# A change to a kernel

A Trainium2 kernel in raw Bass. Each change is traced through the code before it is run; then its result is given, and at the end why.

## The inputs

From the reference program:

~~~python
D_MODEL = 2048
BATCH = 1
SEQ = 256
DEPTH = 1
SSD_EXPAND = 2
SSD_D_INNER = SSD_EXPAND * D_MODEL
SSD_HEAD_DIM = 64
SSD_N_HEADS = SSD_D_INNER // SSD_HEAD_DIM
SSD_N_GROUPS = 8
SSD_D_STATE = 128
SSD_CONV_WIDTH = 4
SSD_CHUNK = 128
SSD_XBC = SSD_D_INNER + 2 * SSD_N_GROUPS * SSD_D_STATE
ATTN_HEAD_DIM = 64
ATTN_N_Q_HEADS = D_MODEL // ATTN_HEAD_DIM
ATTN_N_KV_HEADS = ATTN_N_Q_HEADS // 8
ATTN_Q_WIDTH = ATTN_N_Q_HEADS * ATTN_HEAD_DIM
ATTN_KV_WIDTH = ATTN_N_KV_HEADS * ATTN_HEAD_DIM
ATTN_WINDOW = 128
ROPE_THETA = 10000.0
FFN_HIDDEN = 5632
DEEPNORM_ALPHA = (2 * DEPTH) ** 0.25
DEEPNORM_BETA = (8 * DEPTH) ** -0.25
LN_EPS = 1e-5
RMS_EPS = 1e-5
PROJ_SIZES = (SSD_D_INNER, SSD_XBC, SSD_N_HEADS, ATTN_Q_WIDTH, ATTN_KV_WIDTH, ATTN_KV_WIDTH, D_MODEL, D_MODEL)
PROJ_SPLITS = tuple(int(s) for s in np.cumsum(PROJ_SIZES)[:-1])
PROJ_WIDTH = int(sum(PROJ_SIZES))
kernel_name = 'hybrid_ssd_swa_sink_macaron_deepnorm'
~~~

The reference program's inputs, by name, type and shape:

~~~text
x: float32 [1, 256, 2048]
positions: int32 [1, 256]
ffn1_w_gate: float32 [1, 2048, 5632]
ffn1_w_up: float32 [1, 2048, 5632]
ffn1_w_down: float32 [1, 5632, 2048]
ln1_g: float32 [1, 2048]
ln1_b: float32 [1, 2048]
w_in: float32 [1, 2048, 16960]
conv_w: float32 [1, 4, 6144]
conv_b: float32 [1, 6144]
dt_bias: float32 [1, 64]
a_log: float32 [1, 64]
d_skip: float32 [1, 64]
ssd_norm_g: float32 [1, 4096]
w_ssd_o: float32 [1, 4096, 2048]
attn_sinks: float32 [1, 32]
w_attn_o: float32 [1, 2048, 2048]
w_out: float32 [1, 2048, 2048]
ln2_g: float32 [1, 2048]
ln2_b: float32 [1, 2048]
ffn2_w_gate: float32 [1, 2048, 5632]
ffn2_w_up: float32 [1, 2048, 5632]
ffn2_w_down: float32 [1, 5632, 2048]
ln3_g: float32 [1, 2048]
ln3_b: float32 [1, 2048]
~~~

## The kernel

This version passes the check below. Parts that the changes do not touch are left out, as marked.

~~~python
from contextlib import ExitStack
import numpy as np
import concourse.bass as bass
from concourse import mybir
F32 = mybir.dt.float32
F32R = mybir.dt.float32r
I32 = mybir.dt.int32
ALU = mybir.AluOpType
ACT = mybir.ActivationFunctionType
AX = mybir.AxisListType
P = 128
SEQ = 256
TOK = SEQ // P
D = 2048
KD = D // P
F = 5632
KF = F // P
W = 512
NC_D = D // W
# ... lines 20 to 22 left out
HEADS = 64
HD = 64
GROUPS = 8
HPG = HEADS // GROUPS
TPG = W // P
NS = 128
XBC = DI + 2 * GROUPS * NS
# ... lines 30 to 32 left out
KVH = 4
QPK = QH // KVH
# ... lines 35 to 43 left out
DT0 = X0 + XBC
Q0 = DT0 + HEADS
K0 = Q0 + D
V0 = K0 + KVH * HD
GS0 = V0 + KVH * HD
# ... lines 49 to 52 left out
LAST_UNIT = [(0, 1), (2,), (3,), (4,), (5,), (6, 7), (8,), (9,), (10,), (11,), (12, 13), (14, 15), (), (), (), ()]
EARLY = 3
EARLY_V = 1
HALVED = 3
CHUNK_READY = (3, 4, 6, 8)
LAND = 4
SPLIT = 4
# ... lines 60 to 66 stand in the diff
    "merge": (NC_D, [(8, 0), (16, 1)]),
    "out": (1, [(8, 0), (8, 1), (8, 0), (8, 1)]),
    "up2": (NC_F, [(8, 0), (8, 1)]),
    "down2": (2, [(22, 0), (22, 1)]),
}
LN_USES = [(f"t{u}", u % 4) for u in range(8)]
SPARE = {
# ... lines 74 to 77 left out
    "attn": (KVH, [("qa", 0), ("qb", 1)] + [(f"s{h}", h % 4) for h in range(QPK)]
# ... lines 79 to 91 left out
    base, at = {}, 0
# ... lines 93 to 100 left out
def loads(phase, i, l):
    base, per = SLABS[phase]
    n = base // LAND + i * (per // LAND) + l // LAND + 1
    double = 8 // LAND
    if base > SLABS["ssd"][0]:
        n = n + GROUPS * double
    if phase == "ssd":
        n = n + i * (2 * double) + sum(m % 24 // 8 == 1 for m in range(l % LAND, l + 1, LAND))
# ... lines 109 to 111 left out
    at = 0
# ... lines 113 to 121 left out
    at = 0
# ... lines 123 to 128 left out
    at = 0
# ... lines 130 to 138 left out
        self.i, self.per, self.first, self.k = i, per, first, 0
# ... lines 140 to 160 left out
def build_decoder_layer(nc, x, positions, ffn1_w_gate, ffn1_w_up, ffn1_w_down, ln1_g, ln1_b, w_in, conv_w, conv_b,
# ... lines 162 to 170 left out
    win, wso, wao, wou = tiles(w_in), tiles(w_ssd_o), tiles(w_attn_o), tiles(w_out)
# ... lines 172 to 176 left out
    with ctx:
        land = sb("land", [P, LAND, 2, W])
        w_hi = sb("w_hi", [P, SPLIT, 2, W], F32R)
        w_lo = sb("w_lo", [P, SPLIT, 2, W], F32R)
# ... lines 181 to 188 left out
        K = 1024
        a_hi = placed("a_hi", [P, KD, SEQ], F32R, 96 * K)
        a_lo = placed("a_lo", [P, KD, SEQ], F32R, 112 * K)
# ... lines 192 to 250 left out
        acc = ctx.enter_context(nc.psum_tensor("acc", [P, 4, W], F32))
        spare = ctx.enter_context(nc.psum_tensor("spare", [P, 4, W], F32))
        landed = [sem(f"landed{r}") for r in range(LAND)]
        high = sem("high")
        rest = sem("rest")
# ... lines 256 to 302 left out
        resid_in = sem("resid_in")
        kept_out = sem("kept_out")
        stored = sem("stored")
        block = ctx.enter_context(nc.Block())
        @block.sync
        def _(sp):
            def load(phase, i, l, *sources, width=W):
                n = slab_no(phase, i, l)
                if not (phase == "up1" and isinstance(i, int) and n < LAND):
                    if (phase, l + 1) in SHARED_WAITS:
                        sp.wait_ge(rest, n - LAND + 2)
                    elif (phase, l) not in SHARED_WAITS:
                        sp.wait_ge(rest, n - LAND + 1)
                part = width // len(sources)
                for k, src in enumerate(sources):
                    sp.dma_start(land[:, l % LAND, :, k * part:(k + 1) * part], src).then_inc(landed[l % LAND], 16)
            def up(f, phase, i, x_before={}):
                for l in range(16):
                    if l in x_before:
                        first_x(x_before[l])
                    k = 2 * (l % 8)
                    load(phase, i, l, ffn_w[f][l // 8][:, k:k + 2, bass.ds(i * W, W)])
            def down(f, phase):
                with sp.Fori(0, 2) as j:
                    for l in range(44):
                        c, k = l // 22, 2 * (l % 22)
                        load(phase, j, l, ffn_w[f][2][:, k:k + 2, bass.ds(j * 2 * W + c * W, W)])
            def first_x(c):
                sp.dma_start(resid[:, :, c * W:(c + 1) * W], x_view[:, :, c * W:(c + 1) * W]).then_inc(x_in[c], 16)
            first_x(0)
            up(1, "up1", 0, {1: 1, 3: 2, 5: 3})
# ... lines 334 to 345 stand in the diff
                    load("attn", j, l, win[:, k:k + 2, bass.ds(j * W + (Q0 if l < 8 else GA0), W)])
            for j in range(2):
                for l, (c, slab) in enumerate(ATTN_O_ORDER[j]):
                    at = (2 * j + c) * W
                    load("attn_o", j, l, wao[:, 2 * slab:2 * slab + 2, at:at + W])
            with sp.Fori(0, GROUPS // 2) as i:
                for s in range(2):
                    for l in range(24):
                        k = 2 * (l % 8)
                        if l // 8 == 1:
                            load("ssd", i, s * 24 + l, *(win[:, k:k + 2, bass.ds(i * 2 * NS + (c + s * NS), NS)]
                                                         for c in (B0, C0)), width=2 * NS)
                        else:
                            c = (X0 if l < 8 else Z0) + s * W
                            load("ssd", i, s * 24 + l, win[:, k:k + 2, bass.ds(i * 2 * W + c, W)])
            with sp.Fori(0, NC_D) as i:
                for l in range(24):
                    if l < 8:
                        load("merge", i, l, win[:, 2 * l:2 * l + 2, bass.ds(i * W + GS0, W)])
                    else:
                        k = 2 * (l - 8)
                        load("merge", i, l, wso[:, k:k + 2, bass.ds(i * W, W)])
            for l in range(32):
                c, k = l // 8, 2 * (l % 8)
                load("out", 0, l, wou[:, k:k + 2, c * W:(c + 1) * W])
            with sp.Fori(0, NC_F) as i:
                up(2, "up2", i)
            down(2, "down2")
            sp.wait_ge(stored, 16 * TOK * NC_D)
        @block.gpsimd
        def _(pool):
# ... lines 377 to 400 left out
            for src, q, r in ((conv_w[0, 0:2, :].rearrange("j (t p) -> (j t) p", p=P), 0, 0),
# ... lines 402 to 408 left out
                pool.dma_start(par[r:r + src.shape[0], q, :], src).then_inc(par_in, 16)
# ... lines 410 to 418 left out
            def reciprocal_root(dst, src, n=TOK):
                ch.link(pool.tensor_tensor(dst, src, eps[:, :].to_broadcast([P, n]), ALU.add))
# ... lines 421 to 434 left out
            with pool.Fori(0, KVH) as j:
# ... lines 436 to 461 left out
            def ssd(i, first):
                for s in range(2):
# ... lines 464 to 474 left out
                    for t in range(TOK):
                        m = seg[:, s, :, t * P:(t + 1) * P]
                        pool.tensor_tensor(m, m, grp_d[:, s, t, :].unsqueeze(2).to_broadcast([P, HPG, P]),
                                           ALU.subtract).then_inc(apart, 1)
# ... lines 479 to 504 left out
        def _(pe):
# ... lines 506 to 523 left out
            def slab(phase, i, c, s, a, b, width=W, at=None):
# ... lines 525 to 532 left out
                pe.wait_ge(rest, slab_no(phase, i, l) + 1)
                for k in range(2):
                    first, last = s == 0 and k == 0, s == n_slabs - 1 and k == 1
                    for t in range(TOK):
                        to = acc[:, 2 * pair + t, 0:width]
                        rows_hi = a[:, 2 * s + k, t * P:(t + 1) * P]
                        rows_lo = b[:, 2 * s + k, t * P:(t + 1) * P]
                        hi, lo = w_hi[:, l % SPLIT, k, 0:width], w_lo[:, l % SPLIT, k, 0:width]
                        pe.matmul(to, rows_hi, hi, start=first, stop=False)
                        pe.matmul(to, rows_hi, lo, start=False, stop=False)
                        mm = pe.matmul(to, rows_lo, hi, start=False, stop=last)
                mm.then_inc(used, 1)
            def last_slabs(phase, i, c, a, b):
# ... lines 546 to 549 left out
                for t in range(TOK):
                    for s in tail:
                        l = before + s
                        if t == 0:
                            pe.wait_ge(rest, slab_no(phase, i, l) + 1)
                        for k in range(2):
                            to = acc[:, 2 * pair + t, :]
                            rows_hi = a[:, 2 * s + k, t * P:(t + 1) * P]
                            rows_lo = b[:, 2 * s + k, t * P:(t + 1) * P]
                            hi, lo = w_hi[:, l % SPLIT, k, :], w_lo[:, l % SPLIT, k, :]
                            pe.matmul(to, rows_hi, hi, start=False, stop=False)
                            pe.matmul(to, rows_hi, lo, start=False, stop=False)
                            mm = pe.matmul(to, rows_lo, hi, start=False, stop=s == n_slabs - 1 and k == 1)
                        if t == 1:
                            mm.then_inc(used, 1)
                        elif s == n_slabs - 1:
                            mm.then_inc(half, 1)
# ... lines 567 to 589 left out
            def up(phase, i, first, ln, x_no):
                for l in range(16):
# ... lines 592 to 602 left out
                    slab(phase, i, l // 8, l % 8, a_hi, a_lo)
# ... lines 604 to 630 left out
            def slab_of_heads(s):
                l = PHASES["kvdt"][1][0][0] + s
                pair, use = acc_use("kvdt", 0, 1)
                if s == 0:
# ... lines 635 to 648 stand in the diff
                    slab("kvdt", 0, 0, l, a_hi, a_lo)
                else:
                    slab_of_heads(l - 8)
                if l + 4 < 8:
                    ln_turn("ln1", l + 4, 0)
            def scores(j, heads):
                if 0 in heads:
# ... lines 656 to 658 left out
                for h in heads:
# ... lines 660 to 665 left out
            def turn_probs(j, heads):
                for h in heads:
# ... lines 668 to 672 left out
            def weighted(j):
# ... lines 674 to 682 left out
                for h in range(QPK):
                    to = spare[:, bank, h * HD:(h + 1) * HD]
                    pe.matmul(to, pT[:, h, P:2 * P], v_j[:, 0, :], start=True, stop=False)
                    last = pe.matmul(to, pT[:, h, 2 * P:3 * P], v_j[:, 1, :], start=False, stop=True)
                last.then_inc(bank_in[bank], 1)
            def attn_tail(j, at):
                if at == 0:
                    scores(j, (4, 5))
                if at == 1:
                    scores(j, (6, 7))
                if 5 <= at <= 8:
                    turn_probs(j, (2 * (at - 5), 2 * (at - 5) + 1))
                if at == 10:
                    weighted(j)
                if at == 13:
                    wait_bank("attn", j, "o0")
                    wait_bank("attn", j, "o1")
                    turn_rows("attn", j, ("oa", "ob"), o_tok)
            def attn(j, first):
                for l in range(16):
                    if first and l == 1:
                        pe.wait_ge(k_rotated, 1)
                        for b, what in enumerate(("ka", "kb")):
                            bank = free_bank("prep", 0, what)
                            for k in range(2):
                                for t in range(TOK):
                                    src = k_rot[:, t, 2 * b + k, :, :].rearrange("p a d -> p (a d)")
                                    last = turn(bank, k * SEQ + t * P, src)
                            last.then_inc(bank_in[bank], 1)
                    if first and l == 2:
                        pair, use = acc_use("kvdt", 0, 1)
                        pe.wait_ge(acc_out[pair], use + 1)
                        bank = free_bank("prep", 0, "raw")
                        for t in range(TOK):
                            last = turn(bank, t * HEADS, rows_sb[:, t * P:(t + 1) * P], HEADS)
# ... lines 718 to 720 left out
                    if not first:
                        attn_tail(j - 1, l)
# ... lines 723 to 729 left out
                    slab("attn", j, l // 8, l % 8, a_hi, a_lo)
            def decays_cumulated():
# ... lines 732 to 735 left out
                for t in range(TOK):
                    pe.matmul(spare[:, bank, t * HEADS:(t + 1) * HEADS], upper[:, :], adt[:, t, :],
                              start=True, stop=True)
                pe.matmul(spare[:, bank, 2 * HEADS:3 * HEADS], ones[:, :], adt[:, 0, :], start=True, stop=True
# ... lines 740 to 748 left out
            wait_bank("attn", KVH - 2, "oa")
            wait_bank("attn", KVH - 2, "ob")
            for j in range(2):
                for l, (c, k) in enumerate(ATTN_O_ORDER[j]):
                    for at in LAST_UNIT[l] if j == 0 else ():
                        attn_tail(KVH - 1, at)
                    if j == 0 and l == 12:
                        wait_bank("attn", KVH - 1, "oa")
                        wait_bank("attn", KVH - 1, "ob")
# ... lines 758 to 795 left out
            def ssd(i, first):
                for s in range(2):
                    g = i * 2 + s
                    for l in range(24):
# ... lines 800 to 820 left out
                        slab("ssd", i, c, l % 8, a_hi, a_lo, 2 * NS if c % 3 == 1 else W)
# ... lines 822 to 827 left out
            def merge(i, first):
                for l in range(24):
# ... lines 830 to 837 left out
                    if l < 8:
                        slab("merge", i, 0, l, a_hi, a_lo)
# ... lines 840 to 852 left out
                slab("out", 0, l // 8, l % 8, o_hi, o_lo)
            last_slabs("out", 0, 3, o_hi, o_lo)
            ffn(2, "ln2", TOK * NC_D)
        @block.scalar
        def _(act):
            ch = Chain(act, s_seq)
            def split(phase, i, l, width=W):
                n = slab_no(phase, i, l)
                act.wait_ge(landed[l % LAND], loads(phase, i, l) * 16)
                if not (isinstance(n, int) and n < SPLIT):
                    act.wait_ge(used, n - SPLIT + 1)
                act.activation(w_hi[:, l % SPLIT, :, 0:width], land[:, l % LAND, :, 0:width], ACT.Copy
                               ).then_inc(high, 1)
            def bank_ready(phase, u, what):
                bank, use = spare_use(phase, u, what)
                act.wait_ge(bank_in[bank], use + 1)
                return bank
            def read_bank(phase, u, what):
# ... lines 871 to 879 left out
            def high_tiles(phase, u, names, dst, k0, scale=1.0):
                for b, what in enumerate(names):
                    bank = bank_ready(phase, u, what)
                    act.activation(dst[:, bass.ds(k0 + 2 * b, 2), :], two_tiles(bank), ACT.Copy, scale=scale
                                   ).then_inc(tile_hi, 1)
            def ln_tile(phase, u, cols):
                bank = bank_ready(phase, 0, f"t{u}")
                if cols is None:
                    act.activation(a_hi[:, 2 * u:2 * u + 2, :], two_tiles(bank), ACT.Copy).then_inc(tile_hi, 1)
                    return
                for k in range(2):
                    last = act.activation(a_hi[:, 2 * u + k, :], two_tiles(bank)[:, k, :], ACT.Identity,
# ... lines 892 to 902 left out
            def up(phase, i, first, ln, cols):
                for l in range(16):
# ... lines 905 to 918 left out
                    if not (phase == "up2" and first and l < EARLY):
                        split(phase, i, l)
            def ffn(f, ln, cols):
# ... lines 922 to 925 left out
                for j in range(2):
                    for l in range(44):
                        if j == 0 and l == 6:
                            high_tiles(phase, NC_F - 1, ("ga", "gb"), g_hi, (NC_F - 1) * 4)
                        split(f"down{f}", j, l)
            ffn(1, "xT", None)
            for l in range(EARLY):
                split("kvdt", 0, l)
# ... lines 934 to 947 stand in the diff
                    act.activation(soft[:, 32 + 2 * h:40 + 2 * h], soft[:, 32 + 2 * h:40 + 2 * h], ACT.Exp)
                for b, (c0, c1) in enumerate(((0, P), (P, 3 * P))):
                    col = 2 * h + b
# ... lines 951 to 953 left out
            def attn_tail(j, at):
                if at == 2:
                    pair, gate = acc_ready("attn", j, 1)
                    act.activation(gate_a[:, :, bass.ds(j * W, W)], gate, ACT.Tanh, scale=0.5
                                   ).then_inc(acc_out[pair], 1)
                if 5 <= at <= 8:
                    exp_head(j, 2 * (at - 5))
                    exp_head(j, 2 * (at - 5) + 1)
                if at == 14:
                    high_tiles("attn", j, ("oa", "ob"), o_hi, j * 4)
            def attn(j, first):
                for l in range(16):
                    if not first:
                        attn_tail(j - 1, l)
                    if first and l == 2:
                        pair, steps = acc_ready("kvdt", 0, 1)
                        act.activation(rows_sb[:, :], steps[0:HEADS, 0, 0:SEQ], ACT.Copy).then_inc(acc_out[pair], 1)
# ... lines 971 to 975 left out
                    if first and l == 3:
                        for b, what in enumerate(("ka", "kb")):
                            bank = bank_ready("prep", 0, what)
                            act.activation(kT[:, 2 * b:2 * b + 2, :], two_tiles(bank), ACT.Copy
                                           ).then_inc(bank_out[bank], 1)
                    if first and l == 12:
                        bank = bank_ready("prep", 0, "rows")
                        act.activation(rows_sb[:, :], spare[0:HEADS, bank, 0:SEQ], ACT.Copy
# ... lines 984 to 987 left out
                    if first and l == 13:
# ... lines 989 to 991 left out
                        act.activation(spl[:, 0, 0:HEADS], spl[:, 0, 0:HEADS], ACT.Exp)
                        act.activation(vec_d[:, :, 5, :], vec_d[:, :, 1, :], ACT.Exp).then_inc(dec_s, 1)
                    if l == 13:
                        for b, what in enumerate(("qa", "qb")):
                            bank = bank_ready("attn", j, what)
                            act.activation(qT[:, 2 * b:2 * b + 2, :], two_tiles(bank), ACT.Copy
                                           ).then_inc(bank_out[bank], 1)
                    split("attn", j, l)
            attn(0, True)
            act.wait_ge(kept_out, 16 * NC_D)
            with act.Fori(1, KVH) as j:
# ... lines 1003 to 1011 stand in the diff
                act.wait_ge(bank_in[bank], use + 1)
                act.activation(sz[:, :, :], z, ACT.Silu).then_inc(acc_out[pair], 1)
            def ssd_tail(i, s, g, at):
                if at == 0:
                    for t in range(TOK):
                        bank = bank_ready("ssd", g, f"x{t}")
                        act.activation(xs[:, t, :], spare[:, bank, :], ACT.Copy).then_inc(bank_out[bank], 1)
                if at == 5:
                    bank = bank_ready("ssd", g, "cb")
                    act.activation(b_tok[:, :], spare[:, bank, 0:P], ACT.Copy).then_inc(b_out, 1)
# ... lines 1022 to 1026 left out
                if at == 9:
                    bank = bank_ready("ssd", g, "st")
                    act.activation(state[:, :], spare[:, bank, :], ACT.Copy).then_inc(bank_out[bank], 1)
# ... lines 1030 to 1035 left out
                if at == 16:
                    act.wait_ge(rms_p, g + 1)
                    for t in range(TOK):
                        last = act.activation(sz[:, t, :], sz[:, t, :], ACT.Copy, scale=rms[:, t:t + 1])
                    last.then_inc(scaled, 1)
                if at == 18:
                    for b, what in enumerate(("ya", "yb")):
                        bank = bank_ready("ssd", g, what)
                        for k in range(2):
                            ct = 2 * b + k
                            last = act.activation(y_hi[:, bass.ds(g * TPG + ct, 1), :], two_tiles(bank)[:, k:k + 1, :],
                                                  ACT.Copy, scale=grp_c[:, s, 30 + ct:31 + ct])
# ... lines 1048 to 1054 left out
                last.then_inc(taps, 1)
            def ssd(i, first):
                for s in range(2):
                    g = i * 2 + s
# ... lines 1059 to 1066 stand in the diff
                        if l == 11:
                            pair, x_acc = acc_ready("ssd", i, 3 * s)
                            if not (first and s == 0):
                                bank_ready("ssd", g - 1, "bc")
                            act.activation(u_tok[:, :, :], x_acc, ACT.Copy).then_inc(acc_out[pair], 1)
# ... lines 1072 to 1075 left out
                        if l == 20:
                            pair, bc = acc_ready("ssd", i, 3 * s + 1)
                            bank_ready("ssd", g, "xb")
                            act.activation(u_tok[:, :, 0:2 * NS], bc[:, :, 0:2 * NS], ACT.Copy
# ... lines 1080 to 1086 left out
                        split("ssd", i, s * 24 + l, W if l // 8 != 1 else 2 * NS)
# ... lines 1088 to 1092 left out
            def merge(i, first):
                for l in range(24):
# ... lines 1095 to 1105 left out
                    split("merge", i, l)
# ... lines 1107 to 1109 left out
            for l in range(32):
                if l == 5:
                    merge_high(NC_D - 1)
                split("out", 0, l)
            for l in range(EARLY):
                split("up2", 0, l)
            ffn(2, "ln2", 2)
            for t in range(TOK):
                act.wait_ge(ln_x, 2 * TOK * NC_D + t + 1)
                for c in range(NC_D):
                    part = resid[:, t, c * W:(c + 1) * W]
                    act.activation(part, part, ACT.Identity, scale=rstd[:, t:t + 1], bias=shift[:, t:t + 1]
                                   ).then_inc(normed, 1)
            for k in range(2 * NC_D):
                t, c = k // NC_D, k % NC_D
                act.wait_ge(biased, k + 1)
                act.dma_start(out_view[:, t, c * W:(c + 1) * W], resid[:, t, c * W:(c + 1) * W]).then_inc(stored, 16)
        @block.vector
        def _(dve):
            ch = Chain(dve, v_seq)
            def split(phase, i, l, width=W):
                dve.wait_ge(high, slab_no(phase, i, l) + 1)
                dve.tensor_tensor(w_lo[:, l % SPLIT, :, 0:width], land[:, l % LAND, :, 0:width],
                                  w_hi[:, l % SPLIT, :, 0:width].bitcast(F32), ALU.subtract).then_inc(rest, 1)
            def bank_ready(phase, u, what):
                bank, use = spare_use(phase, u, what)
                dve.wait_ge(bank_in[bank], use + 1)
                return bank
            def read_done(phase, u, what):
                bank, use = spare_use(phase, u, what)
                dve.wait_ge(bank_out[bank], use + 1)
# ... lines 1141 to 1147 left out
            def rest_tiles(phase, u, names, hi, lo, k0, scale=1.0):
                for b, what in enumerate(names):
# ... lines 1150 to 1152 left out
                    dve.scalar_tensor_tensor(out=lo[:, at, :], in0=two_tiles(bank), scalar=scale,
                                             in1=hi[:, at, :].bitcast(F32), op0=ALU.mult, op1=ALU.subtract
                                             ).then_inc(bank_out[bank], 1)
            def ln_tile(phase, u, cols):
# ... lines 1157 to 1160 left out
                if cols is None:
                    dve.tensor_tensor(a_lo[:, at, :], two_tiles(bank), a_hi[:, at, :].bitcast(F32), ALU.subtract
# ... lines 1163 to 1170 left out
                dve.tensor_tensor(a_lo[:, at, :], h, a_hi[:, at, :].bitcast(F32), ALU.subtract
# ... lines 1172 to 1178 left out
            def evacuate(phase, i, cc, c, scale):
                pair, product = acc_ready(phase, i, cc)
                part = resid[:, :, bass.ds(c * W, W)]
                dve.scalar_tensor_tensor(out=part, in0=product, scalar=scale, in1=part, op0=ALU.mult, op1=ALU.add
# ... lines 1183 to 1186 left out
            def prepare_rows(fills, c):
                part = resid[:, :, bass.ds(c * W, W)]
# ... lines 1189 to 1191 left out
                ch.link(dve.scalar_tensor_tensor(out=part, in0=part, scalar=ALPHA, in1=gain, op0=ALU.mult,
                                                 op1=ALU.mult))
                ch.link(dve.scalar_tensor_tensor(out=part, in0=bias, scalar=ALPHA, in1=part, op0=ALU.mult,
                                                 op1=ALU.add))
            def evacuate_half(phase, i, cc, scale, t, no):
                pair = PHASES[phase][1][cc][1]
                part = resid[:, t, (NC_D - 1) * W:]
# ... lines 1199 to 1202 left out
                moved = dve.scalar_tensor_tensor(out=part, in0=acc[:, 2 * pair + t, :], scalar=scale, in1=part,
# ... lines 1204 to 1210 left out
                ch.link(dve.bn_stats(stats[:, t, NC_D - 1, :], part))
                dve.bn_aggr(mv[:, t, :], stats[:, t, :, :].rearrange("p c n -> p (c n)")).then_inc(ln_v, 1)
            def ln_part(t, c):
                part = resid[:, t, c * W:(c + 1) * W]
                dve.tensor_scalar(part, part, mv[:, t, 0:1], rstd[:, t:t + 1], ALU.subtract, ALU.mult
# ... lines 1216 to 1219 left out
            def ln_first(phase, i, cc, scale, no, after):
                for t in range(TOK):
                    evacuate_half(phase, i, cc, scale, t, no)
                    if t == 0:
                        for l in range(EARLY_V):
                            split(after, 0, l)
# ... lines 1226 to 1235 left out
            def up(phase, i, first, ln, cols):
                for l in range(16):
# ... lines 1238 to 1249 left out
                    if not (phase == "up2" and first and l < EARLY_V):
                        split(phase, i, l)
            def product_of(phase, i):
                product(phase, i - 1)
            def down(f):
                phase = f"down{f}"
                for j in range(2):
                    for l in range(44):
# ... lines 1258 to 1261 left out
                        if l in (18, 36):
                            c = 2 * j + l // 36
                            if f == 1:
                                part = resid[:, :, c * W:(c + 1) * W]
                                dve.wait_ge(resid_in, 16)
                                ch.link(dve.tensor_scalar(part, part, ALPHA, None, ALU.mult))
# ... lines 1268 to 1273 left out
                        split(phase, j, l)
                if f == 1:
                    ln_first(phase, 1, 1, 0.5, 1, "kvdt")
# ... lines 1277 to 1295 left out
            def angles():
# ... lines 1297 to 1302 left out
                angle, n, hi, lo, r = (ang[:, k, :] for k in range(5))
# ... lines 1304 to 1306 left out
                def whole(src, scale):
                    ch.link(dve.tensor_scalar(n, src, scale, magic, ALU.mult, ALU.add))
                    ch.link(dve.tensor_scalar(n, n, magic, None, ALU.subtract))
                def less(dst, src, part):
                    ch.link(dve.scalar_tensor_tensor(out=dst, in0=n, scalar=-part, in1=src, op0=ALU.mult, op1=ALU.add))
                whole(angle, float(1.0 / (2 * np.pi * big)))
                less(hi, angle, a * big)
                less(hi, hi, b * big)
                ch.link(dve.tensor_scalar(lo, n, -c * big, None, ALU.mult))
                whole(hi, float(1.0 / (2 * np.pi)))
                less(hi, hi, a)
                less(hi, hi, b)
                ch.link(dve.tensor_tensor(hi, hi, lo, ALU.add))
                less(r, hi, c)
# ... lines 1321 to 1323 left out
            def rotate(src, dst_lo, dst_hi, heads, signal):
                shape = [P, TOK, heads, HALF]
                cos = cosr[:, :, :].unsqueeze(2).to_broadcast(shape)
                sin = sinr[:, :, :].unsqueeze(2).to_broadcast(shape)
                u1, u2 = src[:, :, :, 0:HALF], src[:, :, :, HALF:HD]
                n = TOK * heads * HALF
                tmp = [rot[:, k, 0:n].rearrange("p (t h d) -> p t h d", t=TOK, h=heads) for k in range(4)]
# ... lines 1331 to 1333 left out
                signal(dve.tensor_tensor(tmp[3], u1, sin, ALU.mult))
                for d in dst_lo:
                    dve.tensor_tensor(d, tmp[0], tmp[1], ALU.subtract)
# ... lines 1337 to 1348 stand in the diff
                    def free_kv(ins):
                        ins.then_inc(acc_out[0], 1)
                        dve.wait_ge(acc_out[0], acc_use("kvdt", 0, 0)[1] + 1)
# ... lines 1352 to 1359 stand in the diff
                def row(k):
                    return head_r[:, k:k + 1, :].to_broadcast([P, TOK, HEADS])
                if part == 0:
                    bank = bank_ready("prep", 0, "raw")
                    dve.wait_ge(row_in, 48)
                    dve.tensor_tensor(v.rearrange(by_token, t=TOK),
                                      spare[:, bank, 0:TOK * HEADS].rearrange(by_token, t=TOK), row(0), ALU.add
# ... lines 1367 to 1370 left out
                if part == 1:
# ... lines 1372 to 1381 left out
                if part == 2:
# ... lines 1383 to 1392 left out
                if part == 3:
                    bank = bank_ready("prep", 0, "acs")
                    for t in range(TOK):
                        last = dve.tensor_copy(vec_d[:, :, t, :],
                                               spare[:, bank, t * HEADS:(t + 1) * HEADS].rearrange(by_group, h=HPG))
                        dve.tensor_copy(vec_d[:, :, 2 + t, :],
                                        dt[:, t * HEADS:(t + 1) * HEADS].rearrange(by_group, h=HPG))
                    ch.link(dve.tensor_copy(vec_d[:, :, 6, :], head_r[:, 2, :].rearrange(by_group, h=HPG)))
                    dve.tensor_tensor(v[:, 0:HEADS].rearrange(by_group, h=HPG),
                                      spare[:, bank, 2 * HEADS:3 * HEADS].rearrange(by_group, h=HPG),
                                      vec_d[:, :, 0, :], ALU.subtract).then_inc(bank_out[bank], 1)
                if part == 4:
                    dve.wait_ge(dec_s, 2)
                    dve.tensor_tensor(vec_d[:, :, 4, :], v[:, 0:HEADS].rearrange(by_group, h=HPG), vec_d[:, :, 2, :],
                                      ALU.mult).then_inc(dec_v, 1)
            def score(j, heads):
                for h in heads:
# ... lines 1410 to 1425 left out
            def attn_tail(j, at):
                if at < 3:
                    score(j, (2 * at + 2, 2 * at + 3))
                if at in (4, 6):
                    maxima(j, (at - 4) // 2)
                if 6 <= at <= 9:
                    for h in (2 * (at - 6), 2 * (at - 6) + 1):
                        bank = bank_ready("attn", j, f"p{h}")
                        dve.tensor_copy(pT[:, h, :], spare[:, bank, 0:3 * P]).then_inc(bank_out[bank], 1)
                if at == 11:
                    dve.wait_ge(prob, j * QPK + QPK)
                    den = soft[:, 48:64]
                    ch.link(dve.tensor_tensor(den, den, soft[:, 32:48], ALU.add))
                    ch.link(dve.reciprocal(den, den))
                    for t in range(TOK):
                        bank = bank_ready("attn", j, f"o{t}")
                        dve.tensor_tensor(o_tok[:, t, :].rearrange("p (h d) -> p h d", d=HD),
                                          spare[:, bank, :].rearrange("p (h d) -> p h d", d=HD),
                                          den.rearrange("p (h b) -> p h b", b=2)[:, :, t:t + 1].to_broadcast([P, QPK, HD]),
                                          ALU.mult).then_inc(bank_out[bank], 1)
                if at == 15:
                    rest_tiles("attn", j, ("oa", "ob"), o_hi, o_lo, j * 4)
            def attn(j, first):
                for l in range(16):
                    if first and l in (6, 8, 9, 12, 14):
                        time_steps((6, 8, 9, 12, 14).index(l))
                    if not first:
                        attn_tail(j - 1, l)
# ... lines 1454 to 1464 left out
                    split("attn", j, l)
            attn(0, True)
            with dve.Fori(1, KVH) as j:
                ch.enter(j, 1, ATTN_LINKS)
                attn(j, False)
                ch.leave(KVH)
            def gate_attention(j, cc):
# ... lines 1472 to 1474 left out
                y_a = acc[:, 2 * pair:2 * pair + 2, :]
                part = gate_a[:, :, bass.ds((j * 2 + cc) * W, W)]
                dve.scalar_tensor_tensor(out=part, in0=part, scalar=1.0, in1=y_a, op0=ALU.add, op1=ALU.mult
# ... lines 1478 to 1484 stand in the diff
                        gate_attention(0, 0)
                    if (j, l) == (1, 2):
                        gate_attention(0, 1)
# ... lines 1488 to 1493 stand in the diff
                col = grp_d[:, s, :, :]
                if at == 0:
                    dve.wait_ge(taps, 3 * g + 3)
# ... lines 1497 to 1505 left out
                if at in (6, 7):
# ... lines 1507 to 1509 left out
                    for h in range(HPG):
                        m = seg[:, s, h, t * P:(t + 1) * P]
                        last = dve.scalar_tensor_tensor(out=m, in0=m, scalar=col[:, 2 + t, h:h + 1], in1=cbm[:, t, :],
# ... lines 1513 to 1532 left out
                if at == 19:
                    for b, what in enumerate(("ya", "yb")):
                        bank = bank_ready("ssd", g, what)
                        dve.wait_ge(tile_hi, high_no("ssd", g, what) + 1)
                        for k in range(2):
                            ct = 2 * b + k
                            tile = bass.ds(g * TPG + ct, 1)
                            last = dve.scalar_tensor_tensor(out=y_lo[:, tile, :], in0=two_tiles(bank)[:, k:k + 1, :],
                                                            scalar=grp_c[:, s, 30 + ct:31 + ct],
                                                            in1=y_hi[:, tile, :].bitcast(F32),
                                                            op0=ALU.mult, op1=ALU.subtract)
                        last.then_inc(bank_out[bank], 1)
            def convolve(s, jobs, signal):
                seen = [None] * len(jobs)
                for back in range(1, CONV):
                    for n, (src, dst, at) in enumerate(jobs):
# ... lines 1549 to 1551 left out
                        ins = dve.scalar_tensor_tensor(out=dst[:, back:], in0=src[:, 0:SEQ - back], scalar=tap,
# ... lines 1553 to 1557 left out
            def ssd(i, first):
                for s in range(2):
                    g = i * 2 + s
                    for l in range(24):
                        if not (first and s == 0):
# ... lines 1563 to 1570 stand in the diff
                        if l in (18, 21):
                            b = (l - 18) // 3
                            dve.wait_ge(taps, 3 * g + b + 1)
                            bank = bank_ready("ssd", g, "xa" if b == 0 else "xb")
# ... lines 1575 to 1581 left out
                        split("ssd", i, s * 24 + l, W if l // 8 != 1 else 2 * NS)
# ... lines 1583 to 1597 left out
            def merge(i, first):
                for l in range(24):
# ... lines 1600 to 1605 left out
                    split("merge", i, l)
# ... lines 1607 to 1609 left out
            for l in range(32):
# ... lines 1611 to 1620 left out
                split("out", 0, l)
# ... lines 1622 to 1627 left out
            def gained(t, c):
                dve.wait_ge(normed, NC_D * t + c + 1)
                part = resid[:, t, c * W:(c + 1) * W]
                gain, bias = (last_rows[:, k, c * W:(c + 1) * W] for k in range(2))
                ch.link(dve.tensor_tensor(part, part, gain, ALU.mult))
                dve.tensor_tensor(part, part, bias, ALU.add).then_inc(biased, 1)
# ... lines 1634 to 1644 left out
def kernel(**inputs):
# ... lines 1646 to 1653 left out
    args.append(nc.dram_tensor("acs_rows", (HEADS, SEQ), F32, kind="Internal").ap())
# ... lines 1655 to 1659 left out
~~~

## The check

Each version is built for the chip and then run in the instruction-level simulator with its race detector on. The run must end, and the outputs must be finite and agree with the reference within bounds. A version can fail by a data race, a semaphore race, a deadlock, NaN or inf, wrong values, a read of memory that it has not written, or a refusal by the build. The simulator fills memory that was never written with NaN and refuses most reads of bytes that still belong to an earlier tile.

## Change 1, to the kernel above

~~~diff
--- before.py
+++ after.py
@@ -60,7 +60,7 @@
 PHASES = {
     "up1": (NC_F, [(8, 0), (8, 1)]),
     "down1": (2, [(22, 0), (22, 1)]),
-    "kvdt": (1, [(8, 0), (8, 1)]),
+    "kvdt": (1, [(8, 0), (4, 1)]),
     "attn": (KVH, [(8, 0), (8, 1)]),
     "attn_o": (2, [(8, 0), (8, 1)]),
     "ssd": (GROUPS // 2, [(8, 0), (8, 1), (8, 0), (8, 1), (8, 0), (8, 1)]),
@@ -334,12 +334,11 @@
             with sp.Fori(1, NC_F) as i:
                 up(1, "up1", i)
             down(1, "down1")
-            for l in range(16):
-                k = 2 * (l % 8)
-                if l < 8:
-                    load("kvdt", 0, l, win[:, k:k + 2, K0:K0 + W])
-                else:
-                    load("kvdt", 0, l, win[:, k:k + 2, DT0:DT0 + HEADS], width=HEADS)
+            for l in range(8):
+                load("kvdt", 0, l, win[:, 2 * l:2 * l + 2, K0:K0 + W])
+            for l in range(8, 12):
+                k = 4 * (l - 8)
+                load("kvdt", 0, l, *(win[:, k + a:k + 4:2, DT0:DT0 + HEADS] for a in range(2)), width=2 * HEADS)
             with sp.Fori(0, KVH) as j:
                 for l in range(16):
                     k = 2 * (l % 8)
@@ -635,14 +634,16 @@
                     pe.wait_ge(acc_out[pair], use)
                 pe.wait_ge(rest, slab_no("kvdt", 0, l) + 1)
                 to = acc[0:HEADS, 2 * pair, 0:SEQ]
-                for k in range(2):
-                    hi, lo = w_hi[:, l % SPLIT, k, 0:HEADS], w_lo[:, l % SPLIT, k, 0:HEADS]
-                    pe.matmul(to, hi, a_hi[:, 2 * s + k, :], start=s == 0 and k == 0, stop=False)
-                    pe.matmul(to, hi, a_lo[:, 2 * s + k, :], start=False, stop=False)
-                    mm = pe.matmul(to, lo, a_hi[:, 2 * s + k, :], start=False, stop=s == 7 and k == 1)
+                for q in range(4):
+                    k, a = q // 2, q % 2
+                    at = 4 * s + q
+                    hi, lo = (w[:, l % SPLIT, k, a * HEADS:(a + 1) * HEADS] for w in (w_hi, w_lo))
+                    pe.matmul(to, hi, a_hi[:, at, :], start=s == 0 and q == 0, stop=False)
+                    pe.matmul(to, hi, a_lo[:, at, :], start=False, stop=False)
+                    mm = pe.matmul(to, lo, a_hi[:, at, :], start=False, stop=s == 3 and q == 3)
                 mm.then_inc(used, 1)
             ln_turn_first("ln1", 0)
-            for l in range(16):
+            for l in range(12):
                 if l < 8:
                     wait_bank("ln1", 0, f"t{l}")
                 if l < 8:
@@ -934,14 +935,14 @@
             act.wait_ge(used, slab_no("down1", 1, 43) + 1)
             for k, src in enumerate((dt_bias, a_log, d_skip)):
                 act.dma_start(head_r[:, k, :], src[0].partition_broadcast(P)).then_inc(row_in, 16)
-            for l in range(16):
+            for l in range(12):
                 if l < 8:
                     ln_tile("ln1", l, 0)
                 if l == 11:
                     _, kv = acc_ready("kvdt", 0, 0)
                     act.activation(v_all[:, :, :], kv[:, :, KVH * HD:], ACT.Copy).then_inc(v_kept, 1)
                 if l >= EARLY:
-                    split("kvdt", 0, l, W if l < 8 else HEADS)
+                    split("kvdt", 0, l, W if l < 8 else 2 * HEADS)
             def exp_head(j, h):
                 act.wait_ge(maxed, 2 * j + h // 4 + 1)
                 if h % 4 == 0:
@@ -1003,9 +1004,12 @@
                 attn(j, False)
             for j in range(2):
                 for l in range(16):
-                    for at in LAST_UNIT[l] if j == 0 else ():
+                    ats = LAST_UNIT[l] if j == 0 else ()
+                    for at in ats[:1]:
                         attn_tail(KVH - 1, at)
                     split("attn_o", j, l)
+                    for at in ats[1:]:
+                        attn_tail(KVH - 1, at)
             def silu_z(i, c, g):
                 pair, z = acc_ready("ssd", i, c)
                 bank, use = spare_use("ssd", g - 1, "yb")
@@ -1059,8 +1063,9 @@
                     for l in range(24):
                         if not (first and s == 0):
                             ssd_tail(i - 1 + s, 1 - s, g - 1, l)
-                        if l in (6, 7):
-                            t = l - 6
+                        late = 7 if first and s == 0 else 0
+                        if l in (6 + late, 7 + late):
+                            t = l - 6 - late
                             act.wait_ge(args, 2 * g + t + 1)
                             view = seg[:, s, :, t * P:(t + 1) * P]
                             act.activation(view, view, ACT.Exp).then_inc(exps, 1)
@@ -1337,12 +1342,14 @@
                 for d in dst_hi:
                     last = dve.tensor_tensor(d, tmp[2], tmp[3], ALU.add)
                 return last
-            for l in range(16):
+            for l in range(12):
                 if l < 8:
                     ln_tile("ln1", l, 0)
                     if l in (0, 1):
                         ln_chunk(l + 2)
-                if l == 13:
+                if l >= EARLY_V:
+                    split("kvdt", 0, l, W if l < 8 else 2 * HEADS)
+                if l == 11:
                     pair, kv = acc_ready("kvdt", 0, 0)
                     dve.wait_ge(trig_s, 1)
                     dve.wait_ge(v_kept, 1)
@@ -1352,8 +1359,6 @@
                     rotate(kv[:, :, 0:KVH * HD].rearrange("p t (h d) -> p t h d", d=HD),
                            [k_rot[:, :, :, d, 0:HALF] for d in range(2)],
                            [k_rot[:, :, :, d, HALF:HD] for d in range(2)], KVH, free_kv).then_inc(k_rotated, 1)
-                if l >= EARLY_V:
-                    split("kvdt", 0, l, W if l < 8 else HEADS)
             def time_steps(part):
                 v, neg, e, s, dt, adt = (spl[:, k, :] for k in range(6))
                 by_token = "p (t h) -> p t h"
@@ -1478,7 +1483,8 @@
                                          ).then_inc(acc_out[pair], 1)
             for j in range(2):
                 for l in range(16):
-                    for at in LAST_UNIT[l] if j == 0 else ():
+                    ats = LAST_UNIT[l] if j == 0 else ()
+                    for at in ats[:1]:
                         attn_tail(KVH - 1, at)
                     if (j, l) == (0, 15):
                         dve.wait_ge(acc_out[1], acc_use("attn", KVH - 1, 1)[1] + 1)
@@ -1488,6 +1494,8 @@
                     if (j, l) == (1, 11):
                         gate_attention(1, 0)
                     split("attn_o", j, l)
+                    for at in ats[1:]:
+                        attn_tail(KVH - 1, at)
             def heads_of(view, n=W):
                 return view.rearrange("p (h d) -> p h d", d=HD)
             def ssd_tail(i, s, g, at):
@@ -1563,8 +1571,9 @@
                             ssd_tail(i - 1 + s, 1 - s, g - 1, l)
                         elif l == 3:
                             gate_attention(1, 1)
-                        if l in (4, 5):
-                            t = l - 4
+                        late = 7 if first and s == 0 else 0
+                        if l in (4 + late, 5 + late):
+                            t = l - 4 - late
                             dve.wait_ge(apart, 2 * g + t + 1)
                             m = seg[:, s, :, t * P:(t + 1) * P]
                             dve.tensor_scalar(m, m, 0.0, None, ALU.min).then_inc(args, 1)
~~~

### Trace

**Step 1. The diff in order.**
- `PHASES["kvdt"]`: second accumulation falls from 8 slabs to 4, so the phase has 12 slabs; every later slab number moves by 4.
- `sync`, kvdt loads: l 0..7 unchanged in kind; l 8..11 make two DMAs each into `land[:, l % 4, :, 0:128]`, on `landed[l % 4]`.
- `slab_of_heads`: four row tiles per slab, from `w_hi`/`w_lo` columns 0:64 and 64:128, into `acc[0:64, 2*pair, 0:256]`; loop to 12.
- `scalar`: kvdt loop to 12, split width 128.
- `scalar` attn_o: second entry of a `LAST_UNIT` pair moves behind the split.
- `scalar` ssd: the first group's `exps` move from l 6, 7 to 13, 14.
- `vector` kvdt: loop to 12, split moved before the rotation, rotation at l 11.
- `vector` attn_o and ssd: the matching moves; `args` of the first group at l 11, 12.

**Step 2. Layout of a double slab.** Do the halves reach the right rows? For l = 9, `k = 4`; source a = 0 is `win[:, 4:8:2]`, tiles 4 and 6; a = 1 is `win[:, 5:8:2]`, tiles 5 and 7. Inside `load`, `part = 128 // 2 = 64`, so `land[:, 1, kk, a*64:(a+1)*64]` holds tile 4 + 2*kk + a. PE for s = 1 takes `k, a = q // 2, q % 2` and `at = 4 * s + q`, which is 4 + 2k + a. For s = 0 the tiles are 0..3, and for s = 3 they are 12..15. The 64 stationary columns give output partitions 0..63, and 256 fp32 columns fit one bank. Start is set at s = 0, q = 0 only and stop at s = 3, q = 3. The arithmetic agrees.

**Step 3. Slab numbers.** Does 12 break the ring of four? `up1` has 11 × 16 = 176 slabs (F / W = 11), `down1` 2 × 44 = 88, so kvdt begins at 264 and attn at 276. Both divide by 4, so `l % LAND` still equals the slab's slot. One `used`, one `high` and one `rest` per slab remain, as the printed splits and `mm.then_inc(used, 1)` show. The `SHARED_WAITS` table is left out.

**Step 4. How many landings does `split` expect?** The producer line is `.then_inc(landed[l % LAND], 16)`, inside `for k, src in enumerate(sources)`. So each of kvdt slabs 8..11 now raises its semaphore by 32, one slab on each of the four semaphores. The consumer line is `act.wait_ge(landed[l % LAND], loads(phase, i, l) * 16)`.

`loads` gives `base // LAND + i * (per // LAND) + l // LAND + 1`, plus `GROUPS * double` for phases behind ssd, plus the ssd term under `if phase == "ssd"`. The diff contains no hunk there. Lines 109 to 111 are left out, but they are unchanged and had to return single counts for the old kvdt slabs; the printed terms count doubles of ssd alone.

By hand for slot 0:
- kvdt l = 4: 264 // 4 + 1 + 1 = 68, so the wait is 1088. 68 loads have been made on that slot. Correct.
- kvdt l = 8: 66 + 2 + 1 = 69, so the wait is 1104. The two DMAs carry the semaphore from 1088 to 1120. Full landing is 1120, and the wait asks for 1104.
- attn l = 0: 276 // 4 + 0 + 0 + 1 = 70, so the wait is 1120. That value is already reached by the second DMA of kvdt l = 8, with attn's own load still to come.

**Step 5. Does anything else order the second DMA?** Slot 0 at kvdt l = 8 is loaded after `rest` has released the previous tenant, so its earlier increments are all in. The two new DMAs are issued by `sp` back to back with no wait between them, and both increment `landed[0]`. The Trainium skill's DMA page says that two DMAs in flight on one semaphore can fill each other's count, and that queue order does not order their completion. So 1104 can be met by the first DMA's increments, the second's, or parts of both.

After that wait the scalar engine runs `act.activation(w_hi[:, l % SPLIT, :, 0:width], land[:, l % LAND, :, 0:width], ACT.Copy)` with width 128, reading both halves. One half may still be in transit. The `high` wait on the vector engine follows this same activation and adds no DMA order. No printed wait closes the gap.

**Step 6. Later trips.** A middle trip, attn j = 1, l = 0: 69 + 4 + 0 + 1 = 74, wait 1184, while the loads on slot 0 up to it make 75 × 16 = 1200. The deficit of one load stays. In the last phase, `down2`, every wait is likewise one load behind. Each can be met before its own slab lands, so later splits may take the previous tenant's weights. Nothing hangs from this, since the waits ask for too little.

**Step 7. Kvdt order on the engines.** Can the rotation deadlock at l = 11? ACT copies V before its split of 11, and that split does not wait for the rotation. DVE splits 11, then waits `v_kept` and `trig_s`. PE's pair 0 is complete after slab 7, so `acc_ready("kvdt", 0, 0)` is satisfiable. PE reads `k_rot` only behind `k_rotated`. Order holds.

**Step 8. The attn_o moves.** At l = 0 the pair is (0, 1), at l = 5 (6, 7), at 10 (12, 13), at 11 (14, 15). ACT's tail 7 now follows split 5, which needs of PE only `used` of slab 1 of that phase; PE's turn for tail 7 stands before slab 5, so it waits without a cycle. DVE's `rest_tiles` at 15 follows split 11 and precedes split 12, while PE waits for "oa" and "ob" at l 12. No circular wait is visible.

**Step 9. The ssd delay.** For the first group DVE makes `args` at l 11 and 12, before those splits; ACT waits for them at 13 and 14. Neither needs a later split. The readers of `exps` are DVE's tail at 6, 7 of the next group, well afterwards. Other lines are left out.

**Step 10. Weighing.** The missed double count is the fault. It is first met at kvdt l = 8, on the wait itself: two unordered DMA increments can each satisfy 1104. The unordered read of `land` against the second DMA's write comes one instruction later, and wrong weights later still. A detector could name the data race instead, but the ambiguous wait comes first. The forecast is a failure by semaphore race.

Verdict before the run: it fails with a semaphore race (chance of passing: 4 in 100).

### Result

The version failed with a semaphore race.

~~~text
SemaphoreRace: Activation (I-10529) waits for semaphore $100 landed0 >= 1104, which can be met by SP (I-604) (incremented it to 1104) and also by SP (I-605) (incremented it to 1120): on hardware the wait may pass after either.
~~~

## Trying a fix

Step 4 found it: `loads` omits the doubled kvdt slab, so Activation's wait on `landed0` asks 1104, met by SP I-604 or I-605. A repair must count one extra load per slot from kvdt l = 8 through every later phase, as step 6's lasting deficit requires.

~~~diff
--- before.py
+++ after.py
@@ -103,4 +103,6 @@
     n = base // LAND + i * (per // LAND) + l // LAND + 1
     double = 8 // LAND
+    if base > SLABS["kvdt"][0] or (phase == "kvdt" and l >= 8):
+        n = n + 1
     if base > SLABS["ssd"][0]:
         n = n + GROUPS * double
~~~

Kvdt l = 8 now waits for 69 + 1 = 70 loads, or 1120, which only both DMAs together reach. Attn l = 0 then waits for 71 loads, or 1136, and j = 1 for 75, or 1200; later phases carry the same extra load. The count is the same on all four slots. What remains is a fault that this one hid, in the moved attention and ssd work or in the left-out `SHARED_WAITS`; the printed orders speak against it. Chance of passing: 80 in 100.

The patched version passed the check.

The run confirms that the raised count cures the fault: `split` waits for both DMAs, the order needed and no more. The change is kept whole. "A repair must count one extra load" is too strong: `load` with one source adds 16, so a slab filled by one DMA would fit the old count. The moved rotation, attn_o and ssd hunks passed together but were not tested alone, and the patched version was not run on a chip.

## Why change 1 failed

For a wait for at least a count that a DMA still in flight has to fill, another DMA's increment that it did not count is safe only when it is ordered after the wait or after the counted increments; the second DMA was ordered after neither. The Trainium skill's DMA page backs this for the chip: two DMAs in flight on one semaphore can fill each other's count. Before the change each kvdt slab was one DMA, so one load per slab was right.

The trace in hindsight. The forecast of a semaphore race was right. Steps 4 and 5 decided it and hold: the count lacks the doubled load, and nothing orders the two DMAs. Step 10 is wrong in a detail: the read of `land` does not come one instruction after the wait on `landed`, because `split` first runs `act.wait_ge(used, n - SPLIT + 1)`; that wait does not order the two DMAs either. Step 4 leaned on left-out lines of `loads`, Step 3 left `SHARED_WAITS` open, and Steps 8 and 9 rested partly on left-out PE and vector lines. The patched version keeps the moved rotation, attn_o and ssd orders and passed, so the check found no fault in them or in the shorter kvdt phase. Step 6's stale later splits were not seen in a run; the patch also raises the counts of the later phases and so removes their cause.

To carry over. When a load is split into several DMAs that each increment a shared landing semaphore, recompute the waiting side's count for that slab and every later one; where nothing orders the DMAs, a wait for fewer than all increments can be met by any of them.
